# A change to a kernel

A Trainium2 kernel in raw Bass. Each change is traced through the code before it is run; then its result is given, and at the end why.

## The inputs

From the reference program:

~~~python
D_MODEL = 1024
BATCH = 1
SEQ = 512
DEPTH = 2
DEC_BATCH = 1
DEC_SEQ = 64
PAST_LEN = 512
CHUNK = 64
NORM_EPS = 1e-6
GLA_HEADS = 4
GLA_DV = D_MODEL // 2 // GLA_HEADS
GLA_DK = GLA_DV // 2
GLA_K = GLA_HEADS * GLA_DK
GLA_V = GLA_HEADS * GLA_DV
GLA_LR = 16
GLA_GATE_NORMALIZER = 16.0
RWKV_N = 64
RWKV_C = D_MODEL // 2
RWKV_HEADS = RWKV_C // RWKV_N
RWKV_W_LR = 64
RWKV_A_LR = 64
RWKV_G_LR = 128
RWKV_GN_EPS = 64e-5
GLA_COLS = 2 * GLA_K + 2 * GLA_V + GLA_LR
RWKV_COLS = 3 * RWKV_C + RWKV_W_LR + RWKV_A_LR + RWKV_G_LR
IN_COLS = GLA_COLS + RWKV_COLS
MIX_WIDTH = GLA_V + RWKV_C
D_FF = 2816
CONV_W = 3
kernel_name = 'hymba_gla_rwkv7_convffn_stream_step'
_drawn_inputs = setup_inputs
def setup_inputs(seed: int = 0) -> dict:
    key = jax.random.key(seed)
    ks = jax.random.split(key, 30)
    f32 = jnp.float32
    def nrm(k, shape, s):
        return jax.random.normal(k, shape, f32) * s
    return {
        'x_prompt': nrm(ks[0], (BATCH, SEQ, D_MODEL), 1.0),
        'x_sample': nrm(ks[1], (DEC_BATCH, DEC_SEQ, D_MODEL), 1.0),
        'state_gla': nrm(ks[2], (DEPTH, DEC_BATCH, GLA_HEADS, GLA_DK, GLA_DV), 0.1),
        'state_rwkv': nrm(ks[3], (DEPTH, DEC_BATCH, RWKV_HEADS, RWKV_N, RWKV_N), 0.1),
        'state_rwkv_shift': nrm(ks[4], (DEPTH, DEC_BATCH, RWKV_COLS), 1.0),
        'cache_ffn_conv': nrm(ks[5], (DEPTH, DEC_BATCH, CONV_W - 1, D_FF), 1.0),
        'norm_mix': 1.0 + nrm(ks[6], (DEPTH, D_MODEL), 0.02),
        'w_in': nrm(ks[7], (DEPTH, D_MODEL, IN_COLS), D_MODEL ** -0.5),
        'gla_gate_w2': nrm(ks[8], (DEPTH, GLA_LR, GLA_K), GLA_LR ** -0.5),
        'gla_gate_b': nrm(ks[9], (DEPTH, GLA_K), 0.1),
        'gla_norm_w': 1.0 + nrm(ks[10], (DEPTH, GLA_DV), 0.02),
        'rwkv_mu': jax.random.uniform(ks[11], (DEPTH, RWKV_COLS), f32),
        'rwkv_w0': nrm(ks[12], (DEPTH, RWKV_C), 0.5),
        'rwkv_w2': nrm(ks[13], (DEPTH, RWKV_W_LR, RWKV_C), 0.1),
        'rwkv_a0': nrm(ks[14], (DEPTH, RWKV_C), 0.1),
        'rwkv_a2': nrm(ks[15], (DEPTH, RWKV_A_LR, RWKV_C), 0.1),
        'rwkv_g2': nrm(ks[16], (DEPTH, RWKV_G_LR, RWKV_C), RWKV_G_LR ** -0.5),
        'rwkv_k_k': 0.85 + nrm(ks[17], (DEPTH, RWKV_C), 0.05),
        'rwkv_k_a': 1.0 + nrm(ks[18], (DEPTH, RWKV_C), 0.05),
        'rwkv_r_k': nrm(ks[19], (DEPTH, RWKV_HEADS, RWKV_N), 0.1),
        'rwkv_ln_w': 1.0 + nrm(ks[20], (DEPTH, RWKV_C), 0.02),
        'rwkv_ln_b': nrm(ks[21], (DEPTH, RWKV_C), 0.01),
        'w_out': nrm(ks[22], (DEPTH, MIX_WIDTH, D_MODEL), MIX_WIDTH ** -0.5),
        'norm_ffn': 1.0 + nrm(ks[23], (DEPTH, D_MODEL), 0.02),
        'ffn_w_up': nrm(ks[24], (DEPTH, D_MODEL, 2 * D_FF), D_MODEL ** -0.5),
        'ffn_conv_w': nrm(ks[25], (DEPTH, CONV_W, D_FF), CONV_W ** -0.5),
        'ffn_conv_b': nrm(ks[26], (DEPTH, D_FF), 0.01),
        'ffn_w_down': nrm(ks[27], (DEPTH, D_FF, D_MODEL), D_FF ** -0.5),
        'norm_final': 1.0 + nrm(ks[28], (D_MODEL,), 0.02),
    }
def setup_inputs(seed=0):
    import zlib
    import numpy as np
    out = dict(_drawn_inputs(seed))
    spreads = {}
    factors = {'gla_norm_w': 4.079,
     'rwkv_k_k': 14.052,
     'rwkv_ln_w': 5.299,
     'rwkv_ln_b': 21.455,
     'ffn_conv_b': 6.909,
     'norm_final': 7.498}
    for name, (base, spread) in spreads.items():
        noise = np.random.default_rng([zlib.crc32(name.encode()), seed]).standard_normal(out[name].shape)
        drawn = base * np.exp(spread * noise) if base else spread * noise
        out[name] = __import__('jax').numpy.asarray(drawn.astype(out[name].dtype))
    for name, factor in factors.items():
        out[name] = (out[name] * factor).astype(out[name].dtype)
    return out
~~~

## The kernel

This version passes the check below. Parts that the changes do not touch are left out, as marked.

~~~python
from contextlib import ExitStack
import concourse.bass as bass
from concourse import mybir
F32 = mybir.dt.float32
F32R = mybir.dt.float32r
BF16 = mybir.dt.bfloat16
ALU = mybir.AluOpType
ACT = mybir.ActivationFunctionType
P = 128
D = 1024
SEQ = 512
DEC = 64
DEPTH = 2
TOK = SEQ + DEC
C = 64
HT = TOK // 2
NCH = TOK // C
KT = D // P
# ... lines 19 to 22 left out
NP = RC // P
GLA_COLS = 2 * GK + 2 * GV + 16
RWKV_COLS = 3 * RC + 256
RT = RWKV_COLS // P
# ... lines 27 to 31 left out
FT = F // P // HALVES
# ... lines 33 to 37 left out
ROWS_A, ROWS_B = {}, {}
# ... lines 39 to 44 left out
NA = _n
# ... lines 46 to 50 left out
PAIRS = dict(rwkv=0, gla=RT // 2, out=RT // 2 + GT // 2, ffn=RT // 2 + GT // 2 + KT // 2)
FFN_PAIRS = FT + KT // 2
# ... lines 53 to 66 left out
PRE_DV = ["zc", "zg", "lr", "kk0", "kk1", "cum0", "kk2", "cum1", "kk3", "cum2", "cum3", "nl0", "nm0", "nl1", "nm1", "mx0",
# ... lines 68 to 75 left out
PE_F = ["gram", "tok", "L1A", "L1B", "L2A", "L2B", "L3A", "L3B", "L4A", "L4B", "L5A", "L5B"]
# ... lines 77 to 101 left out
def program(nc, x_prompt, x_sample, state_gla, state_rwkv, state_rwkv_shift, cache_ffn_conv,
# ... lines 103 to 106 left out
    with ExitStack() as ctx:
        def sb(name, shape, dt=F32, scope=ctx):
            return scope.enter_context(nc.sbuf_tensor(name, shape, dt))
        def sem(name):
            return ctx.enter_context(nc.semaphore(name))
        x = sb("x", [P, KT, TOK])
        ident = sb("ident", [P, P])
# ... lines 114 to 125 left out
        rows_g = sb("rows_g", [(2 * DEPTH + 1) * KT, P])
        gains = sb("gains", [P, (2 * DEPTH + 1) * KT])
        nrs = sb("nrs", [P, TOK])
        tsum = sb("tsum", [P, 5])
        trs = sb("trs", [P, 5])
        one_mu = sb("one_mu", [P, RT])
        scal = sb("scal", [P, 3])
# ... lines 133 to 143 left out
        raw = [sb(f"raw{s}", [P, FT * P]) for s in range(2)]
        whi = [sb(f"whi{s}", [P, FT * P], F32R) for s in range(2)]
        wlo = [sb(f"wlo{s}", [P, FT * P], F32R) for s in range(2)]
# ... lines 147 to 154 left out
        staged = flat[:, 0:3 * NP * C].rearrange("p (a h t) -> p a h t", a=3, h=NP)
# ... lines 156 to 172 left out
        tok = [cut([P, 2, 3, 2, C]) for _ in range(2)]
# ... lines 174 to 202 left out
        with ExitStack() as s2:
            xin = sb("xin", [P, 5, D], scope=s2)
        yout = xin
        RW = sb("RW", [P, RT + 2 * NP, TOK])
        R, KK, KA = RW[:, 0:RT], RW[:, RT:RT + NP], RW[:, RT + NP:RT + 2 * NP]
        cum = sb("cum", [P, NP, NCH * CP])
        G = sb("G", [P, GT, TOK])
        cg = sb("cg", [P, 2, NCH * CP])
# ... lines 211 to 213 left out
        PS = [ctx.enter_context(nc.psum_tensor(f"ps{i}", [P, 1024], F32)) for i in range(4)]
        def bank(b):
            return PS[b // 2][:, 512 * (b % 2):512 * (b % 2) + 512]
        gr = [bank(0), bank(1)]
        tk = [bank(2), bank(3)]
        zb, gb, pb = bank(4), bank(6), bank(7)
# ... lines 220 to 231 left out
        def pcol(name, j=0, n=1):
            at, _ = ROWS_A[name] if name in ROWS_A else (NA + ROWS_B[name][0], 0)
            return par[:, at + j:at + j + n]
        def gain(c, k):
            at = c // 2 + (c % 2) * DEPTH if c < 2 * DEPTH else 2 * DEPTH
            return gains[:, at * KT + k:at * KT + k + 1]
        x_loaded = [sem(f"x_loaded{b}") for b in range(5)]
        t_sum, t_rs, t_diag, t_wide = sem("t_sum"), sem("t_rs"), sem("t_diag"), sem("t_wide")
        rows_loaded = sem("rows_loaded")
        small_loaded = sem("small_loaded")
        wlr_loaded, wlr_scaled = sem("wlr_loaded"), sem("wlr_scaled")
        states_loaded = sem("states_loaded")
        w_loaded = [sem(f"w_loaded{s}") for s in range(2)]
        w_hi = [sem(f"w_hi{s}") for s in range(2)]
        w_lo = [sem(f"w_lo{s}") for s in range(2)]
        tile_done = [sem(f"tile_done{s}") for s in range(2)]
        psum_free = [sem(f"psum_free{s}") for s in range(2)]
        consts = sem("consts")
        x_turned = sem("x_turned")
        x_copied = sem("x_copied")
        par_turned = sem("par_turned")
        par_ready = sem("par_ready")
        n_sq = sem("n_sq")
        n_acc = sem("n_acc")
        n_sum = sem("n_sum")
        n_rs = sem("n_rs")
        n_t = sem("n_t")
        gains_loaded, gains_turned, gains_ready = sem("gains_loaded"), sem("gains_turned"), sem("gains_ready")
        n_hi = sem("n_hi")
        n_lo = sem("n_lo")
        r_scaled, r_own, r_pad, r_out = sem("r_scaled"), sem("r_own"), sem("r_pad"), sem("r_out")
        silu_done = sem("silu_done")
        pre_pe = sem("pre_pe")
        pre_act = sem("pre_act")
        pre_dve = sem("pre_dve")
        st_pe = sem("st_pe")
        st_dve = sem("st_dve")
        pe_f, ac_f, dv_f, po_f = sem("pe_f"), sem("ac_f"), sem("dv_f"), sem("po_f")
# ... lines 270 to 274 left out
        po_s = sem("po_s")
# ... lines 276 to 287 left out
        def pre(order, l, name):
            return l * len(order) + order.index(name) + 1
        def nth(order, n, name):
            return n * len(order) + order.index(name) + 1
# ... lines 292 to 297 left out
        BLOCKS = [(0, DEC)] + [(DEC + P * b, P) for b in range(SEQ // P)]
        @block.sync
        def _(sp):
            def load(s, k, dst, src):
                sp.wait_ge(w_lo[s], k)
                sp.dma_start(dst, src).then_inc(w_loaded[s], 16)
            def in_tile(l, s, k, col):
                load(s, k, raw[s][:, 0:KT * P].rearrange("p (k m) -> p k m", m=P),
                     w_in[l].rearrange("(k p) c -> p k c", p=P)[:, :, bass.ds(col, P)])
            def x_block(b):
                t0, w = BLOCKS[b]
                src = x_sample[0] if b == 0 else x_prompt[0, t0 - DEC:t0 - DEC + w, :]
# ... lines 310 to 316 left out
            for l in range(0, DEPTH):
# ... lines 318 to 387 left out
                for g, (sh, co) in enumerate(((shift_s, conv_s), (shift_p, conv_p))):
# ... lines 389 to 393 left out
            for n in range(len(Y_ACT)):
                for done, (b, half) in ((y_act, Y_ACT[n]), (y_dve, Y_DVE[n])):
                    t0, w = BLOCKS[b]
                    cc = slice(half * HALF, (half + 1) * HALF)
                    dst = y_sample[0, :, cc] if b == 0 else y_prompt[0, t0 - DEC:t0 - DEC + w, cc]
# ... lines 399 to 401 left out
            sp.wait_ge(stored, 64 * DEPTH)
            sp.wait_ge(states_out, 128 * DEPTH)
        @block.gpsimd
        def _(po):
            e = nc.gpsimd
            n = 0
            def const(ins):
# ... lines 409 to 411 left out
                po.wait_ge(consts, n)
# ... lines 413 to 415 left out
            const(e.memset(ident[:, :], 1.0))
            keep(ident[:, :], [[1, P]], 0, -1)
            keep(ident[:, :], [[-1, P]], 0, 1)
            for j, value in enumerate((EPS, 10 * LN2, GN_EPS)):
                const(e.memset(scal[:, j:j + 1], value))
            const(e.memset(mean128[:, :], 1.0 / 128))
            const(e.memset(tsum[:, :], 1.0))
# ... lines 423 to 431 left out
            def masks(hp):
                h = slice(64 * hp, 64 * hp + 64)
# ... lines 434 to 441 left out
                for m, step, sign in ((m_bd, -1, 1), (m_be, 1, -1)):
                    own = m[h, :]
                    keep(own, [[step, C]], -1, sign)
                    v = own.rearrange("p (b j) -> p b j", j=32)
                    keep(v, [[-32, 2], [0, 32]], 0, 1)
                    keep(v, [[32, 2], [0, 32]], 31, -1)
            def split(s, k, width):
                po.wait_ge(w_hi[s], k + 1)
                e.tensor_tensor(wlo[s][:, 0:width], raw[s][:, 0:width], whi[s][:, 0:width].bitcast(F32),
                                ALU.subtract).then_inc(w_lo[s], 1)
            def spare_split(k):
                po.wait_ge(w_hi[0], k + 1)
                e.tensor_tensor(spare_lo[:, :], raw[0][:, 0:KT * P], spare_hi[:, :].bitcast(F32),
                                ALU.subtract).then_inc(w_lo[0], 1)
            masks(0)
# ... lines 457 to 463 stand in the diff
                    po.wait_ge(pre_act, pre(PRE_AC, l, f"bi{p}"))
                    for b in range(2):
                        e.tensor_tensor(rest_lo[b], G[:, 8 + p, b * HT:(b + 1) * HT], rest_hi[b].bitcast(F32),
                                        ALU.subtract).then_inc(po_b, 1)
                for it in range(1 if l == 0 else 0, RT // 2):
                    for s in range(2):
                        split(s, turn(s, l, PAIRS["rwkv"] + it), KT * P)
                for it in range(0, GT // 2):
                    for s in range(2):
# ... lines 473 to 478 stand in the diff
                    n = l * NCH + j
                    for X, N in ((0, "A"), (1, "B")):
                        po.wait_ge(dv_f, nth(DV_F, n, "E"))
                        e.tensor_tensor(DET[1][:, X, :, 1, :], DET[0][:, X, :, 0, :],
                                        ident2[:, :].unsqueeze(1).broadcast_to([P, 2, C]), ALU.add).then_inc(po_f, 1)
                def group(g):
                    c0, w = GROUPS[g][0] * C, GROUPS[g][1] * C
                    return l * len(GROUPS) + g, slice(c0, c0 + w)
                def finish_o(g):
                    m, cc = group(g)
                    po.wait_ge(silu_done, (l + 1) * NP)
                    po.wait_ge(dv_o, l * len(GROUPS) + g + 1)
                    e.tensor_tensor(G[:, 4:8, cc], G[:, 4:8, cc], G[:, 8:12, cc], ALU.mult).then_inc(po_o, 1)
                def finish_y(g):
                    m, cc = l * N_Y + g, group(g)[1]
                    po.wait_ge(pre_act, pre(PRE_AC, l, "g3"))
                    po.wait_ge(dv_y, nth(DV_Y, m, "yn3"))
# ... lines 496 to 511 stand in the diff
                        stage(i + 2)
                    if i >= 1 and i % 2 == 1:
                        finish_o(i // 2)
                        if i >= 3:
                            finish_y(i // 2 - 1)
                spare_split(turn(0, l, PAIRS["out"] + 1))
                split(1, turn(1, l, PAIRS["out"] + 1), KT * P)
                for it in range(2, KT // 2):
                    for s in range(2):
                        split(s, turn(s, l, PAIRS["out"] + it), KT * P)
                for h in range(0, HALVES):
                    for it in range(0, FT):
                        for s in range(2):
                            split(s, turn(s, l, PAIRS["ffn"] + h * FFN_PAIRS + it), KT * P)
                    for it in range(0, KT // 2):
                        for s in range(2):
                            split(s, turn(s, l, PAIRS["ffn"] + h * FFN_PAIRS + FT + it), FT * P)
        @block.tensor
        def _(pe):
# ... lines 531 to 548 left out
            def passes(s, hi, lo, kt, kts, spare=False):
                wh = (spare_hi if spare else whi[s])[:, kt * P:(kt + 1) * P]
                wl = (spare_lo if spare else wlo[s])[:, kt * P:(kt + 1) * P]
                for lhsT, rhs, a, z in ((wh, hi[:, kt], kt == 0, False), (wh, lo[:, kt], False, False),
                                        (wl, hi[:, kt], False, kt == kts - 1)):
                    mm = both(PS[s], lhsT, rhs, a, z)
                return mm
            def dense(s, k, hi, lo, kts, ready=None, first=0, step=1, spare=False):
                pe.wait_ge(w_lo[s], k + 1)
                pe.wait_ge(psum_free[s], k)
                for kt in range(kts):
                    if ready is not None:
                        pe.wait_ge(ready, first + step * (kt + 1))
# ... lines 562 to 577 stand in the diff
                    pe.wait_ge(t_diag, b + 1)
                    for t in range(t0, t0 + w, C):
                        mm = e.matmul(PS[2][:, t:t + C], mean128[0:w, :], diag[0:w, b, t - t0:t - t0 + C], start=True, stop=True)
                mm.then_inc(t_wide, 1)
            def turn_out(b, half):
                t0, w = BLOCKS[b]
                for k in range(KT // 2):
                    mm = e.transpose(bank(UNITS[b, half])[0:w, k * P:(k + 1) * P], xg[:, half * KT // 2 + k, t0:t0 + w],
                                     ident[:, :])
                mm.then_inc(y_turned, 1)
            def norm_sum(c):
                pe.wait_ge(n_acc, c * (KT + 1))
                both(nsum, mean128[:, :], nacc, True, True).then_inc(n_sum, 1)
            for l in range(0, DEPTH):
                dense(0, turn(0, l, PAIRS["rwkv"]), xh, xl, KT, n_lo, l * NORMS * KT)
                pe.wait_ge(rows_loaded, (l + 1) * 16 * N_ROWS)
                if l == 0:
                    pe.wait_ge(gains_ready, 1)
                else:
                    pe.wait_ge(rows_copied, 2 * l)
                e.transpose(PS[3][:, 0:NA], rows_a[:, :], ident[0:NA, 0:NA])
                e.transpose(PS[3][:, NA:NA + NB], rows_b[:, :], ident[0:NB, 0:NB]).then_inc(par_turned, 1)
                if l > 0:
                    norm_sum(l * NORMS)
                def act(name):
                    pe.wait_ge(pre_act, pre(PRE_AC, l, name))
                def dve(name):
                    pe.wait_ge(pre_dve, pre(PRE_DV, l, name))
# ... lines 606 to 609 left out
                for t in range(1, RT):
                    if l == 0 and t == 1:
                        pe.wait_ge(w_lo[1], 1)
# ... lines 613 to 628 left out
                    if 3 <= t < 7:
# ... lines 630 to 637 left out
                        for tt in (slice(0, 512), slice(512, TOK)):
# ... lines 639 to 682 left out
                def front(sem_, order, j, name):
                    pe.wait_ge(sem_, nth(order, l * NCH + j, name))
                back = glas = front
                def gram(j):
# ... lines 687 to 700 left out
                    mm.then_inc(pe_f, 1)
                def tokens(j):
# ... lines 703 to 708 left out
                    mm.then_inc(pe_f, 1)
                def level(j, hp, k):
# ... lines 711 to 732 left out
                    mm.then_inc(pe_f, 1)
# ... lines 734 to 954 left out
                def out_half(s, b, kts):
                    groups = l * len(GROUPS) + (3 if b == 0 else len(GROUPS))
                    if b == 0 and 0 in kts:
                        pe.wait_ge(w_lo[s], turn(s, l, PAIRS["out"]) + 1)
# ... lines 959 to 962 left out
                    own = slice(b * HT, (b + 1) * HT)
# ... lines 964 to 1003 left out
                for h in range(HALVES):
# ... lines 1005 to 1012 left out
                    for it in range(0, KT // 2):
                        for s in range(2):
# ... lines 1015 to 1017 left out
                            if l == DEPTH - 1 and h == 1 and 2 * it + s == KT - 2:
                                pe.wait_ge(rows_copied, 2 * DEPTH)
# ... lines 1020 to 1022 left out
                            if first and h == 1:
                                pe.wait_ge(r_own, (l + 1) * RT * 2)
                                e.transpose(PS[3][0:2 * RT, 0:P], last_rows[:, :, :].rearrange("p a b -> p (a b)"), ident[:, :])
                                e.transpose(PS[3][0:4 * (F // P), P:2 * P],
                                            last_conv[:, :, :].rearrange("p a b -> p (a b)"), ident[:, :])\
                                 .then_inc(rows_turned, 1)
            c = DEPTH * NORMS - 1
            pe.wait_ge(n_acc, (c + 1) * (KT + 1))
            pe.wait_ge(psum_free[1], turn(1, DEPTH - 1, PAIRS["ffn"] + (HALVES - 1) * FFN_PAIRS + FT + KT // 2))
            for b, (t0, w) in enumerate(BLOCKS):
                mm = e.matmul(bank(3)[:, b:b + 1], nacc[:, t0:t0 + P], mean128[:, 0:1], start=True, stop=True)
# ... lines 1034 to 1043 left out
        def _(ac):
            e = nc.scalar
            def norm(c):
                ac.wait_ge(n_sum, c)
                e.activation(by_half(nrs[:, :]), acc(nsum), ACT.Ln, scale=1.0 / KT, bias=scal[:, 0:1])\
                 .then_inc(n_rs, 1)
                ac.wait_ge(n_rs, 2 * c + 1)
                e.activation(nrs[:, :], nrs[:, :], ACT.Exp, scale=-0.5).then_inc(n_rs, 1)
            def split(s, k, width=KT * P):
                ac.wait_ge(w_loaded[s], 16 * k + 16)
                e.activation(whi[s][:, 0:width], raw[s][:, 0:width], ACT.Copy).then_inc(w_hi[s], 1)
            def tile(s, k, width=KT * P):
                ac.wait_ge(tile_done[s], k + 1)
                if width:
                    split(s, k + 1, width)
            def scaled_hi(c, k):
                e.activation(xh[:, k, :], x[:, k, :], ACT.Copy, scale=gain(c, k)).then_inc(n_hi, 1)
# ... lines 1061 to 1064 left out
            def spare_split(k):
                ac.wait_ge(w_loaded[0], 16 * k + 16)
                e.activation(spare_hi[:, :], raw[0][:, 0:KT * P], ACT.Copy).then_inc(w_hi[0], 1)
            def added(l, pair, c, width, after, rows=False, ready=False):
                for k in range(KT):
                    s, it = k % 2, k // 2
                    own = turn(s, l, pair + it)
                    ac.wait_ge(tile_done[s], own + 1)
                    nxt = width if k < KT - 2 else after
                    if nxt and k < KT - 1 and not (ready and k == 0):
                        split(s, own + 1, nxt)
                    if c is not None:
                        ac.wait_ge(psum_free[s], own + 1)
                        if c < 2 * DEPTH:
                            scaled_hi(c, k)
                        else:
                            square(c, k)
                            e.activation(xg[:, k, :], x[:, k, :], ACT.Copy, scale=gain(c, k)).then_inc(n_t, 1)
                    if nxt and k == KT - 1:
                        split(s, own + 1, nxt)
                    if c is not None and c < 2 * DEPTH:
                        square(c, k)
                    if rows and k == 2:
                        ac.wait_ge(rows_turned, l + 1)
                        ac.wait_ge(stored, l * 64)
                        e.activation(rowout[0:2 * RT, 0, :], PS[3][0:2 * RT, 0:P], ACT.Copy).then_inc(rows_copied, 1)
                        e.activation(rowout[0:4 * (F // P), 1, :], PS[3][0:4 * (F // P), P:2 * P], ACT.Copy)\
                         .then_inc(rows_copied, 1)
            ac.dma_start(rows_g[0:DEPTH * KT, :], norm_mix.rearrange("l (k p) -> (l k) p", p=P)).then_inc(gains_loaded, 16)
            ac.dma_start(rows_g[DEPTH * KT:2 * DEPTH * KT, :], norm_ffn.rearrange("l (k p) -> (l k) p", p=P))\
# ... lines 1095 to 1115 stand in the diff
            e.activation(nrs[:, :], PS[2][:, 0:TOK], ACT.Copy).then_inc(n_rs, 2)
            for l in range(0, DEPTH):
                def pe_(name):
                    ac.wait_ge(pre_pe, pre(PRE_PE, l, name))
                def dve(name):
                    ac.wait_ge(pre_dve, pre(PRE_DV, l, name))
                def mine(name):
                    ac.wait_ge(pre_act, pre(PRE_AC, l, name))
                def cells(ap):
                    return ap.rearrange("p (c t) -> p c t", t=CP)[:, :, 1:CP]
                def decays(p):
                    if p == 0:
                        dve("cum3")
                    e.activation(pair3(T[p][:, 0:TOK]), cells(cum[:, p, :]), ACT.Exp, scale=KAPPA).then_inc(pre_act, 1)
                    mine(f"pi{p}")
                    e.activation(cum[:, p, :], cum[:, p, :], ACT.Exp, scale=-KAPPA).then_inc(pre_act, 1)
                def round_rows(p, ready, name, free):
# ... lines 1133 to 1138 left out
                    for b, part in enumerate("hi"):
                        e.activation(rest_hi[b], G[:, 8 + p, b * HT:(b + 1) * HT], ACT.Copy).then_inc(pre_act, 1)
                ac.wait_ge(tile_done[0], turn(0, l, PAIRS["rwkv"]) + 1)
                split(0, turn(0, l, PAIRS["rwkv"]) + 1)
                if l > 0:
                    norm(l * NORMS)
                for t in range(0, RT):
# ... lines 1146 to 1153 left out
                    e.activation(T[2 + s][:, 0:TOK], T[s][:, 1:1 + TOK], ACT.Copy, scale=one_mu[:, j:j + 1]).then_inc(r_own, 1)
                    e.activation(last_rows[:, :, j:j + 1], T[s][:, 64:TOK + 1:SEQ].unsqueeze(2), ACT.Copy).then_inc(r_own, 1)
# ... lines 1156 to 1161 left out
                    if 3 <= t < 7:
# ... lines 1163 to 1166 left out
                        e.activation(cells(cum[:, p, :]), pair3(PS[2][:, 0:TOK]), ACT.Sigmoid,
                                     bias=pcol("w0", p)).then_inc(pre_act, 1)
                        pe_(f"a{p}")
                        e.activation(KA[:, p, :], PS[3][:, 0:TOK], ACT.Sigmoid, bias=pcol("a0", p)).then_inc(pre_act, 1)
# ... lines 1171 to 1176 left out
                    if t == 11:
                        for p in range(NP):
                            dve(f"mx{p}")
                            e.activation(G[:, 8 + p, :], G[:, 8 + p, :], ACT.Ln, scale=float(2 ** 26)).then_inc(pre_act, 1)
                    if t == 12:
                        for p in range(NP):
                            mine(f"ln{p}")
                            e.activation(G[:, 8 + p, :], G[:, 8 + p, :], ACT.Exp, scale=-0.5, bias=scal[:, 1:2])\
# ... lines 1185 to 1188 left out
                def copy_gate(p):
                    dve(f"pl{p}")
                    pe_(f"g{p}")
                    e.activation(gate[:, p, :], PS[3][:, 0:TOK], ACT.Copy).then_inc(pre_act, 1)
                def bonus_bias(p):
                    dve(f"bv{p}")
                    e.activation(T[p][:, 0:TOK], T[p][:, 0:TOK], ACT.Identity, bias=pcol("ln_b", p)).then_inc(pre_act, 1)
                for t in range(0, GT):
                    s = t % 2
                    tile(s, turn(s, l, PAIRS["gla"] + t // 2))
                    if t == 0:
# ... lines 1200 to 1202 left out
                        for q in range(2):
                            dve(f"az{q}")
                            e.activation(G[:, 5 + 2 * q, :], G[:, 5 + 2 * q, :], ACT.Exp, scale=-1.0).then_inc(pre_act, 1)
# ... lines 1206 to 1208 left out
                    if t == 2:
                        for q in range(2):
                            mine(f"ez{q}")
                            e.activation(G[:, 5 + 2 * q, :], G[:, 5 + 2 * q, :], ACT.Ln, bias=1.0).then_inc(pre_act, 1)
                    if t in (4, 5):
                        q = t - 4
                        dve(f"sc{q}")
                        e.activation(pair3(Ei[:, q, :]), cells(cg[:, q, :]), ACT.Exp, scale=-1.0 / 16).then_inc(pre_act, 1)
                        mine(f"ei{q}")
                        e.activation(cg[:, q, :], cg[:, q, :], ACT.Exp, scale=1.0 / 16).then_inc(pre_act, 1)
# ... lines 1219 to 1230 left out
                def step(sem_, order, j, name):
                    ac.wait_ge(sem_, nth(order, l * NCH + j, name))
                def copy_tokens(j):
                    step(pe_f, PE_F, j, "tok")
                    e.activation(tok[j % 2].rearrange("p x a h t -> p x (a h t)"),
                                 PS[1].rearrange("p (x n) -> p x n", x=2)[:, :, 0:6 * C], ACT.Copy).then_inc(ac_f, 1)
                def copy_powers(j, hp, k):
                    step(pe_f, PE_F, j, f"L{k}" + "AB"[hp])
                    src = gr[hp][:, 0:4 * C].rearrange("p (x c t) -> p x c t", x=2, c=2)
                    if k < 4:
                        e.activation(DET[k % 2][:, hp, :, 0:3:2, :], src, ACT.Copy).then_inc(ac_f, 1)
                    else:
                        e.activation(DET[k % 2][:, hp, :, 2, :], src[:, :, 1, :], ACT.Copy).then_inc(ac_f, 1)
                def copy_carried(i):
                    if i != 1:
                        step(pe_b, PE_B, i, "Zc")
                        e.activation(Zc.rearrange("p (h x) t -> p h (x t)", h=2),
                                     PS[0].rearrange("p (h n) -> p h n", h=2)[:, :, 0:2 * C], ACT.Copy).then_inc(ac_b, 1)
                def copy_carried_y(i):
                    if i != 1:
                        step(pe_b, PE_B, i, "Yc")
                        e.activation(Yc[:, :, :], pair3(gb[:, 0:4 * C]), ACT.Copy).then_inc(ac_b, 1)
                def copy_back(i, name, dst, src):
                    step(pe_b, PE_B, i, name)
                    e.activation(dst, pair3(src), ACT.Copy).then_inc(ac_b, 3 if i == 1 and name == "Z1" else 1)
# ... lines 1256 to 1258 left out
                def square_o(g):
# ... lines 1260 to 1262 left out
                    for q in ("oE", "oO"):
                        ac.wait_ge(ac_g, nth(AC_G, l * NCH + sum(GROUPS[g]) - 1, q))
# ... lines 1265 to 1282 left out
                def round_stat(name):
# ... lines 1284 to 1289 left out
                    if kind == "m":
                        ac.wait_ge(dv_a, nth(DV_A, l * NCH + sum(GROUPS[g]) - 1, "Y"))
# ... lines 1292 to 1295 left out
                    for b in range(2):
                        src = R[:, 2 * b:2 * b + 2, cc] if kind == "m" else \
                            pair3(SQ[:, int(kind == "o"), b * 2 * w:(b + 1) * 2 * w], w)
                        e.activation(pair3(rest_hi[b][:, 0:2 * w], w), src, ACT.Copy).then_inc(ac_r, 1)
                def log_o(g):
                    m, cc, w = group(g)
                    ac.wait_ge(pe_o, m + 1)
                    e.activation(SQ[:, 1, 0:NP * w], pb[:, 0:NP * w], ACT.Ln, bias=scal[:, 0:1]).then_inc(ac_o, 1)
                def log_y(g):
                    m, cc, w = group_y(g)
                    ac.wait_ge(pe_y, nth(PE_Y, m, "yvar"))
                    e.activation(SQ[:, 0, 0:NP * w], pb[:, 0:NP * w], ACT.Ln, bias=scal[:, 2:3]).then_inc(ac_y, 1)
                def rstd_o(g):
                    m, cc, w = group(g)
                    ac.wait_ge(ac_o, nth(AC_O, m, "oln"))
                    e.activation(SQ[:, 1, 0:NP * w], SQ[:, 1, 0:NP * w], ACT.Exp, scale=-0.5).then_inc(ac_o, 1)
                def rstd_y(g):
                    m, cc, w = group_y(g)
                    ac.wait_ge(ac_y, nth(AC_Y, m, "yln"))
                    e.activation(SQ[:, 0, 0:NP * w], SQ[:, 0, 0:NP * w], ACT.Exp, scale=-0.5).then_inc(ac_y, 1)
                def mixed_o(g):
# ... lines 1317 to 1321 left out
                    e.activation(mh[:, 0:4, cc], G[:, 4:8, cc], ACT.Copy).then_inc(mo_hi, 1)
                def mixed_y(g):
# ... lines 1324 to 1328 left out
                    e.activation(mh[:, 4:8, cc], R[:, 0:4, cc], ACT.Copy).then_inc(my_hi, 1)
# ... lines 1330 to 1332 left out
                def log_chunk(name, src, dst):
                    ac.wait_ge(pe_e, nth(PE_E, l, "v" + name))
                    e.activation(dst, pair3(src), ACT.Ln, bias=scal[:, 2:3]).then_inc(ac_e, 1)
                for i in range(-1, LAST):
# ... lines 1337 to 1372 left out
                    e.activation(gtok[:, :], gb[:, 0:6 * C], ACT.Copy).then_inc(ac_g, 1)
# ... lines 1374 to 1381 left out
                    for hp in range(2):
                        e.activation(G[:, 4 + hp:7 + hp:2, bass.ds(j * C, C)], pair3((zb, gb)[hp][:, 0:2 * C]), ACT.Copy)\
# ... lines 1384 to 1390 left out
                seventh, eighth = slice((LAST - 1) * C, LAST * C), slice(LAST * C, TOK)
# ... lines 1392 to 1404 left out
                e.activation(stat[:, :], stat[:, :], ACT.Exp, scale=-0.5).then_inc(ac_e, 1)
# ... lines 1406 to 1410 left out
                split(0, turn(0, l, PAIRS["ffn"]) + 1)
                norm(l * NORMS + 1)
                def widen_tile(h, it, next_width):
# ... lines 1414 to 1421 left out
                    e.activation(cv[:, :], up[:, 0:2 + TOK], ACT.Identity, scale=pcol("conv_w", f), bias=pcol("conv_b", f))\
# ... lines 1423 to 1427 left out
                    e.activation(HH(it), hf[:, :], ACT.Copy).then_inc(f_hi, 1)
                def HH(it):
                    return hh[:, it, :] if isinstance(it, int) else hh[:, bass.ds(it, 1), :].squeeze(1)
                for h in range(HALVES):
# ... lines 1432 to 1435 left out
                    added(l, PAIRS["ffn"] + h * FFN_PAIRS + FT, (l + 1) * NORMS if last_half else None, FT * P,
                          0 if last_half and l == DEPTH - 1 else KT * P, last_half)
            c = DEPTH * NORMS
            ac.wait_ge(y_sum, 1)
            e.activation(trs[:, :], bank(3)[:, 0:5], ACT.Ln, scale=1.0 / KT, bias=scal[:, 0:1]).then_inc(y_rs, 1)
            ac.wait_ge(y_rs, 1)
            e.activation(trs[:, :], trs[:, :], ACT.Exp, scale=-0.5).then_inc(y_rs, 1)
            ac.wait_ge(y_rs, 2)
            for unit in Y_ACT:
                (b, half), (t0, w) = unit, BLOCKS[unit[0]]
                ac.wait_ge(y_turned, list(UNITS).index(unit) + 1)
                e.activation(yout[0:w, b, half * HALF:(half + 1) * HALF], bank(UNITS[unit])[0:w, :], ACT.Copy,
                             scale=trs[0:w, b:b + 1]).then_inc(y_act, 1)
# ... lines 1449 to 1459 stand in the diff
                e.scalar_tensor_tensor(out=xl[:, k, :], in0=x[:, k, :], scalar=gain(c, k),
                                       in1=xh[:, k, :].bitcast(F32), op0=ALU.mult, op1=ALU.subtract).then_inc(n_lo, 1)
            def clear_squares():
                e.memset(nacc, 0.0).then_inc(n_acc, 1)
            def add_square(c, k, s):
                dv.wait_ge(n_sq, (c - 1) * KT + k + 1)
                dv.wait_ge(n_acc, (c - 1) * (KT + 1) + k + 1)
                e.scalar_tensor_tensor(out=nacc, in0=nacc, scalar=1.0, in1=nsq[s], op0=ALU.mult, op1=ALU.add).then_inc(n_acc, 1)
# ... lines 1468 to 1473 stand in the diff
            dv.wait_ge(consts, N_CONSTS)
            for l in range(0, DEPTH):
                dv.wait_ge(par_turned, l + 1)
                e.tensor_copy(par[:, :], PS[3][:, 0:NA + NB]).then_inc(par_ready, 1)
                dv.wait_ge(par_ready, l * 4 + 1)
                e.tensor_scalar(one_ka[:, :], pcol("k_a", 0, NP), -1.0, 1.0, ALU.mult, ALU.add).then_inc(par_ready, 1)
                e.tensor_scalar(r_k64[:, :], pcol("r_k", 0, NP), 64.0, None, ALU.mult).then_inc(par_ready, 1)
                e.tensor_scalar(one_mu[:, :], pcol("mu", 0, RT), -1.0, 1.0, ALU.mult, ALU.add).then_inc(par_ready, 1)
                mu, shift = ROWS_A["mu"][0], ROWS_A["shift"][0]
                def pe_(name):
                    dv.wait_ge(pre_pe, pre(PRE_PE, l, name))
                def act(name):
                    dv.wait_ge(pre_act, pre(PRE_AC, l, name))
                def mine(name):
                    dv.wait_ge(pre_dve, pre(PRE_DV, l, name))
                e.memset(cum[:, :, :].rearrange("p a (c t) -> p a c t", t=CP)[:, :, :, 0], 0.0).then_inc(pre_dve, 1)
                e.memset(cg[:, :, :].rearrange("p a (c t) -> p a c t", t=CP)[:, :, :, 0], 0.0).then_inc(pre_dve, 1)
                at = l * KT
                dv.wait_ge(wlr_loaded, 16 * (l + 1))
                e.tensor_tensor(wlr[:, :, 0:LR], wlr[:, :, 0:LR],
                                gains[:, at:at + KT].unsqueeze(2).broadcast_to([P, KT, LR]), ALU.mult).then_inc(wlr_scaled, 1)
                def cells(ap):
                    return ap.rearrange("p (c t) -> p c t", t=CP)[:, :, 1:CP]
                def low_rank():
                    pe_("lr")
                    e.tensor_tensor(by_half(G[:, 7, :]), acc(PS[2]), by_half(nrs[:, :]), ALU.mult).then_inc(pre_dve, 1)
# ... lines 1500 to 1519 left out
                def key(p):
                    row_of(4 + p)
                    e.tensor_scalar(KK[:, p, :], R[:, 4 + p, :], pcol("k_k", p), None, ALU.mult).then_inc(pre_dve, 1)
                def decay_sum(p):
                    act(f"w{p}")
                    mine("zc")
                    e.tensor_tensor_scan(cum[:, p, :], restart[:, :], cum[:, p, :], 0.0, ALU.mult, ALU.add)\
                     .then_inc(pre_dve, 1)
                def key_norm(p):
                    pe_(f"n{p}")
                    e.tensor_scalar(by_half(G[:, 8 + p, :]), acc(PS[2 + p % 2]), 1e-24 / 64, None, ALU.max)\
                     .then_inc(pre_dve, 1)
                def key_rest(p):
                    act(f"ni{p}")
                    for b in range(2):
                        e.tensor_tensor(rest_lo[b], G[:, 8 + p, b * HT:(b + 1) * HT], rest_hi[b].bitcast(F32),
                                        ALU.subtract).then_inc(pre_dve, 1)
                def scale_key(p):
                    act(f"a{p}")
                    e.tensor_scalar(G[:, p, :], KA[:, p, :], pcol("k_a", p), one_ka[:, p:p + 1], ALU.mult, ALU.add)\
                     .then_inc(pre_dve, 1)
                    mine(f"ka{p}")
                    e.scalar_tensor_tensor(out=R[:, 4 + p, :], in0=R[:, 4 + p, :], scalar=1.0, in1=G[:, p, :],
                                           op0=ALU.mult, op1=ALU.mult).then_inc(pre_dve, 1)
                def nk(p):
                    act(f"kn{p}")
                    e.scalar_tensor_tensor(out=KK[:, p, :], in0=KK[:, p, :], scalar=1.0, in1=G[:, 8 + p, :],
                                           op0=ALU.mult, op1=ALU.mult).then_inc(pre_dve, 1)
                def b_vector(p):
                    mine(f"nk{p}")
                    e.scalar_tensor_tensor(out=KA[:, p, :], in0=KK[:, p, :], scalar=1.0, in1=KA[:, p, :],
                                           op0=ALU.mult, op1=ALU.mult).then_inc(pre_dve, 1)
                def rk(p):
                    row_of(p)
                    mine(f"b{p}")
                    e.scalar_tensor_tensor(out=G[:, 8 + p, :], in0=R[:, p, :], scalar=r_k64[:, p:p + 1], in1=R[:, 4 + p, :],
                                           op0=ALU.mult, op1=ALU.mult).then_inc(pre_dve, 1)
                def b_tilde(p):
                    act(f"pi{p}")
                    mine(f"b{p}")
                    e.scalar_tensor_tensor(out=KA[:, p, :], in0=KA[:, p, :], scalar=1.0, in1=T[p][:, 0:TOK],
                                           op0=ALU.mult, op1=ALU.mult).then_inc(pre_dve, 1)
                def k_tilde(p):
                    mine(f"rk{p}")
                    e.scalar_tensor_tensor(out=R[:, 4 + p, :], in0=R[:, 4 + p, :], scalar=1.0, in1=T[p][:, 0:TOK],
                                           op0=ALU.mult, op1=ALU.mult).then_inc(pre_dve, 1)
                def a_tilde(p):
                    act(f"pp{p}")
                    v = cum[:, p, :].rearrange("p (c t) -> p c t", t=CP)
                    e.scalar_tensor_tensor(out=pair3(KK[:, p, :]), in0=pair3(KK[:, p, :]), scalar=-1.0,
                                           in1=v[:, :, 0:C], op0=ALU.mult, op1=ALU.mult).then_inc(pre_dve, 1)
                def r_tilde(p):
                    e.scalar_tensor_tensor(out=pair3(R[:, p, :]), in0=pair3(R[:, p, :]), scalar=1.0, in1=cells(cum[:, p, :]),
                                           op0=ALU.mult, op1=ALU.mult).then_inc(pre_dve, 1)
                def last_decays(p):
                    e.tensor_copy(Plast[:, p, :], cum[:, p, C::CP]).then_inc(pre_dve, 1)
                def logits(q):
                    z, az = G[:, 4 + 2 * q, :], G[:, 5 + 2 * q, :]
                    pe_(f"l{q}")
                    e.tensor_scalar(z, PS[2 + q][:, 0:TOK], pcol("gate_b", q), None, ALU.add).then_inc(pre_dve, 1)
                    mine(f"z{q}")
                    e.scalar_tensor_tensor(out=az, in0=z, scalar=-1.0, in1=z, op0=ALU.mult, op1=ALU.max)\
                     .then_inc(pre_dve, 1)
                def gate_sums():
                    for q in range(2):
                        act(f"lz{q}")
                        e.scalar_tensor_tensor(out=cells(cg[:, q, :]), in0=pair3(G[:, 4 + 2 * q, :]), scalar=0.0,
                                               in1=pair3(G[:, 5 + 2 * q, :]), op0=ALU.min, op1=ALU.subtract)\
                         .then_inc(pre_dve, 1)
                    for q in range(2):
                        mine(f"cg{q}")
                        e.tensor_tensor_scan(cg[:, q, :], restart[:, :], cg[:, q, :], 0.0, ALU.mult, ALU.add)\
                         .then_inc(pre_dve, 1)
                def bonus(p):
                    pe_(f"b{p}")
                    mine(f"kt{p}")
                    e.tensor_tensor(by_half(T[p][:, 0:TOK]), acc(PS[2]), by_half(R[:, 8 + p, :]), ALU.mult)\
                     .then_inc(pre_dve, 1)
                def gla_scaled(q):
# ... lines 1599 to 1601 left out
                    e.scalar_tensor_tensor(out=pair3(G[:, q, :]), in0=pair3(G[:, q, :]), scalar=0.125, in1=cells(cg[:, q, :]),
                                           op0=ALU.mult, op1=ALU.mult).then_inc(pre_dve, 1)
                    e.scalar_tensor_tensor(out=G[:, 2 + q, :], in0=G[:, 2 + q, :], scalar=1.0, in1=Ei[:, q, :],
                                           op0=ALU.mult, op1=ALU.mult).then_inc(pre_dve, 1)
                    e.tensor_copy(EgL[:, q, :], cg[:, q, C::CP]).then_inc(pre_dve, 1)
# ... lines 1607 to 1686 left out
                def step(sem_, order, j, name):
                    dv.wait_ge(sem_, nth(order, l * NCH + j, name))
                def mask_inverse(j):
                    step(pe_f, PE_F, j, "gram")
                    det = DET[0].rearrange("p h x c t -> p (h x) c t")
                    e.tensor_tensor(det[:, :, 0, :], PS[0].rearrange("p (a b t) -> p a b t", a=4, b=2)[:, :, 0, C:2 * C],
                                    m_be[:, :].unsqueeze(1).broadcast_to([P, NP, C]), ALU.mult).then_inc(dv_f, 1)
                    e.tensor_tensor(DET[0][:, :, :, 2, :],
                                    PS[1].rearrange("p (h n) -> p h n", h=2)[:, :, 6 * C:8 * C]
                                    .rearrange("p h (x t) -> p h x t", x=2),
                                    m_bd[:, :].unsqueeze(1).unsqueeze(1).broadcast_to([P, 2, 2, C]), ALU.mult).then_inc(dv_f, 1)
# ... lines 1698 to 1743 left out
                def mask_scores(j):
                    step(pe_g, PE_G, j, "scores")
                    e.tensor_tensor(scm[:, :, :], pair3(gb[:, 384:512]),
                                    m_gram[:, 0, 0:C].unsqueeze(1).broadcast_to([P, 2, C]), ALU.mult).then_inc(dv_g, 1)
# ... lines 1748 to 1769 left out
                def stat_rest(name):
# ... lines 1771 to 1773 left out
                    for b in range(2):
                        src = R[:, 2 * b:2 * b + 2, cc] if kind == "m" else \
                            pair3(SQ[:, int(kind == "o"), b * 2 * w:(b + 1) * 2 * w], w)
                        e.tensor_tensor(pair3(rest_lo[b][:, 0:2 * w], w), src, pair3(rest_hi[b][:, 0:2 * w], w).bitcast(F32),
                                        ALU.subtract).then_inc(dv_r, 1)
# ... lines 1779 to 1790 left out
                def mixed_o(g):
                    m, cc, w = group(g)
                    dv.wait_ge(mo_hi, m + 1)
                    e.tensor_tensor(ml[:, 0:4, cc], G[:, 4:8, cc], mh[:, 0:4, cc].bitcast(F32), ALU.subtract).then_inc(mo_lo, 1)
                def mixed_y(g):
                    m, cc, w = group(g)
                    dv.wait_ge(my_hi, m + 1)
                    e.tensor_tensor(ml[:, 4:8, cc], R[:, 0:4, cc], mh[:, 4:8, cc].bitcast(F32), ALU.subtract).then_inc(my_lo, 1)
# ... lines 1799 to 1908 left out
                def widen(h):
                    for it in range(0, FT):
                        t = (l * HALVES + h) * FT + it
                        f = h * FT + it
                        t0, t1 = (turn(s, l, PAIRS["ffn"] + h * FFN_PAIRS + it) + 1 for s in range(2))
# ... lines 1914 to 1919 left out
                        dv.wait_ge(tile_done[0], t0)
# ... lines 1921 to 1927 left out
                        dv.wait_ge(psum_free[0], t0)
                        for r in range(2):
                            e.tensor_copy(last_conv[:, r:4:2, f:f + 1], up[:, 64 + r:580:SEQ + 2].unsqueeze(2)).then_inc(f_dve, 1)
# ... lines 1931 to 1978 left out
~~~

## The check

Each version is built for the chip and then run in the instruction-level simulator with its race detector on. The run must end, and the outputs must be finite and agree with the reference within bounds. A version can fail by a data race, a semaphore race, a deadlock, NaN or inf, wrong values, a read of memory that it has not written, or a refusal by the build. The simulator fills memory that was never written with NaN and refuses most reads of bytes that still belong to an earlier tile.

## Change 1, to the kernel above

~~~diff
--- before.py
+++ after.py
@@ -457,7 +457,6 @@
             split(0, 0, KT * P)
             po.wait_ge(w_lo[0], 1)
             masks(1)
-            split(1, 0, KT * P)
             assert n == N_CONSTS, n
             for l in range(0, DEPTH):
                 def bonus_rest(p):
@@ -473,6 +472,16 @@
                         split(s, turn(s, l, PAIRS["gla"] + it), KT * P)
                         if 2 * it + s in (3, 5, 8, 11):
                             bonus_rest((3, 5, 8, 11).index(2 * it + s))
+                def stage(j):
+                    cc = slice(j * C, (j + 1) * C)
+                    if j == 0:
+                        for name in ("kt3", "bt3", "ke1"):
+                            po.wait_ge(pre_dve, pre(PRE_DV, l, name))
+                    else:
+                        po.wait_ge(pe_f, nth(PE_F, l * NCH + j - 1, "tok"))
+                    e.tensor_copy(staged[:, 0], KA[:, :, cc]).then_inc(po_s, 1)
+                    e.tensor_copy(staged[:, 1:3].rearrange("p a h t -> p (a h) t"), R[:, 4:12, cc]).then_inc(po_s, 1)
+                stage(0)
                 for s in range(2):
                     split(s, turn(s, l, PAIRS["out"]), KT * P)
                 def start_inverse(j):
@@ -496,16 +505,6 @@
                     e.tensor_tensor(R[:, 0:4, cc], R[:, 0:4, cc], BV[:, :, cc], ALU.add).then_inc(po_y, 1)
                     po.wait_ge(po_y, nth(PO_Y, l * (N_Y - 1) + g, "yb"))
                     e.tensor_tensor(R[:, 0:4, cc], R[:, 0:4, cc], gate[:, :, cc], ALU.mult).then_inc(po_y, 1)
-                def stage(j):
-                    cc = slice(j * C, (j + 1) * C)
-                    if j == 0:
-                        for name in ("kt3", "bt3", "ke1"):
-                            po.wait_ge(pre_dve, pre(PRE_DV, l, name))
-                    else:
-                        po.wait_ge(pe_f, nth(PE_F, l * NCH + j - 1, "tok"))
-                    e.tensor_copy(staged[:, 0], KA[:, :, cc]).then_inc(po_s, 1)
-                    e.tensor_copy(staged[:, 1:3].rearrange("p a h t -> p (a h) t"), R[:, 4:12, cc]).then_inc(po_s, 1)
-                stage(0)
                 for i in range(-1, LAST):
                     start_inverse(i + 1)
                     if i < LAST - 1:
@@ -562,16 +561,24 @@
                     mm = passes(s, hi, lo, kt, kts, spare)
                 mm.then_inc(tile_done[s], 1)
             pe.wait_ge(consts, N_IDENT)
-            pe.wait_ge(gains_loaded, 48)
-            e.transpose(PS[3][:, 0:(2 * DEPTH + 1) * KT], rows_g[:, :], ident[0:(2 * DEPTH + 1) * KT, 0:(2 * DEPTH + 1) * KT])\
-             .then_inc(gains_turned, 1)
+            def keep_warm(n):
+                for _ in range(n):
+                    e.matmul(bank(7)[:, 0:2 * P], ident[:, :], ident[:, :].unsqueeze(1).broadcast_to([P, 2, P]),
+                             start=True, stop=True)
             for b, (t0, w) in enumerate(BLOCKS):
+                if b in (0, 3):
+                    keep_warm(3 if b == 0 else 2)
+                if b == 1:
+                    pe.wait_ge(gains_loaded, 48)
+                    e.transpose(PS[3][:, 0:(2 * DEPTH + 1) * KT], rows_g[:, :], ident[0:(2 * DEPTH + 1) * KT, 0:(2 * DEPTH + 1) * KT])\
+                     .then_inc(gains_turned, 1)
                 pe.wait_ge(x_loaded[b], 16)
                 if b >= 3:
                     pe.wait_ge(x_copied, b - 2)
                 for k in range(KT):
                     mm = e.transpose(PS[b % 3][:, k * P:k * P + w], xin[0:w, b, k * P:(k + 1) * P], ident[0:w, 0:w])
                 mm.then_inc(x_turned, 1)
+            keep_warm(2)
             def spread_rstd():
                 pe.wait_ge(consts, N_EARLY)
                 for b, (t0, w) in enumerate(BLOCKS):
@@ -1095,21 +1102,31 @@
               .then_inc(gains_loaded, 16)
             ac.dma_start(rows_g[2 * DEPTH * KT:, :], norm_final.rearrange("(k p) -> k p", p=P)).then_inc(gains_loaded, 16)
             ac.wait_ge(consts, N_EARLY)
-            for b, (t0, w) in enumerate(BLOCKS):
-                if b == 3:
-                    split(0, 0)
+            def sum_squares(b):
+                t0, w = BLOCKS[b]
                 ac.wait_ge(x_loaded[b], 16)
                 if b > 0:
                     ac.wait_ge(t_sum, b)
                 e.activation(flat[0:w, 0:D], xin[0:w, b, :], ACT.Square, accum_out=tsum[0:w, b:b + 1]).then_inc(t_sum, 1)
-            ac.wait_ge(t_sum, len(BLOCKS))
-            e.activation(trs[:, :], tsum[:, :], ACT.Ln, scale=1.0 / D, bias=scal[:, 0:1]).then_inc(t_rs, 1)
+            def copy_half(b):
+                t0, w = BLOCKS[b]
+                ac.wait_ge(x_turned, b + 1)
+                e.activation(x[:, KT // 2:KT, t0:t0 + w],
+                             PS[b % 3][:, 512:1024].rearrange("p (k t) -> p k t", t=P)[:, :, 0:w], ACT.Copy)
+            for b in range(3):
+                sum_squares(b)
+            split(0, 0)
+            sum_squares(3)
+            copy_half(3)
+            copy_half(4)
             ac.wait_ge(gains_ready, 1)
             ac.wait_ge(x_copied, len(BLOCKS))
             for k in range(KT):
                 scaled_hi(0, k)
-                if k == 1:
-                    split(1, 0)
+            split(1, 0)
+            sum_squares(4)
+            ac.wait_ge(t_sum, len(BLOCKS))
+            e.activation(trs[:, :], tsum[:, :], ACT.Ln, scale=1.0 / D, bias=scal[:, 0:1]).then_inc(t_rs, 1)
             ac.wait_ge(t_rs, 1)
             e.activation(trs[:, :], trs[:, :], ACT.Exp, scale=-0.5).then_inc(t_rs, 1)
             ac.wait_ge(t_wide, 1)
@@ -1449,11 +1466,13 @@
         @block.vector
         def _(dv):
             e = nc.vector
-            dv.wait_ge(gains_turned, 1)
-            e.tensor_copy(gains[:, :], PS[3][:, 0:(2 * DEPTH + 1) * KT]).then_inc(gains_ready, 1)
             for b, (t0, w) in enumerate(BLOCKS):
+                if b == 2:
+                    dv.wait_ge(gains_turned, 1)
+                    e.tensor_copy(gains[:, :], PS[3][:, 0:(2 * DEPTH + 1) * KT]).then_inc(gains_ready, 1)
+                own = KT if b < 3 else KT // 2
                 dv.wait_ge(x_turned, b + 1)
-                e.tensor_copy(x[:, :, t0:t0 + w], PS[b % 3][:, :].rearrange("p (k t) -> p k t", t=P)[:, :, 0:w])\
+                e.tensor_copy(x[:, 0:own, t0:t0 + w], PS[b % 3][:, 0:own * P].rearrange("p (k t) -> p k t", t=P)[:, :, 0:w])\
                  .then_inc(x_copied, 1)
             def scaled_lo(c, k):
                 dv.wait_ge(n_hi, c * KT + k + 1)
@@ -1468,6 +1487,9 @@
             dv.wait_ge(x_copied, len(BLOCKS))
             for k in range(KT):
                 scaled_lo(0, k)
+            dv.wait_ge(w_hi[1], 1)
+            e.tensor_tensor(wlo[1][:, 0:KT * P], raw[1][:, 0:KT * P], whi[1][:, 0:KT * P].bitcast(F32),
+                            ALU.subtract).then_inc(w_lo[1], 1)
             dv.wait_ge(t_rs, 2)
             for b in range(len(BLOCKS)):
                 e.tensor_scalar(diag[:, b, :], ident[:, :], trs[:, b:b + 1], 128.0, ALU.mult, ALU.mult).then_inc(t_diag, 1)
~~~

### Trace

1. Hunks in order.
 - Pool: `split(1, 0, KT * P)` is removed (wlo[1], w_lo[1]).
 - Pool: `stage` and `stage(0)` move ahead of the first two "out" splits (staged, part of `flat`; po_s).
 - PE: `keep_warm` matmuls are added into bank(7); the gains transpose (PS[3], gains_turned) moves into trip b == 1.
 - ACT: square sums are reordered, with `sum_squares(4)` late. `copy_half(3)` and `copy_half(4)` are added (reading PS[0] and PS[1] columns 512:1024, writing x[:, 4:8]). `split(1, 0)` follows all the `scaled_hi`.
 - DVE: the gains copy moves to b == 2; the x copy shrinks to k = 0..3 for b = 3, 4.
 - DVE: the first wlo[1] subtraction is added, incrementing w_lo[1].

2. Does w_lo[1] now have two incrementers that can pass each other? DVE makes the first increment after `dv.wait_ge(w_hi[1], 1)`. Pool's first remaining one is split(1, 1), since for l = 0 the loop starts at it = 1, and it waits w_hi[1] >= 2. ACT raises that second count in `tile`, after tile_done[1] >= 1, which PE signals after it has waited w_lo[1] >= 1. The DVE increment therefore precedes Pool's. The reload of raw[1] also waits w_lo[1] >= 1. The operands are SBUF tensors, all starting at partition 0, so no mixed-quadrant input arises. The order is closed by `pe.wait_ge(w_lo[1], 1)`.

3. Does moving `stage(0)` block Pool or lose an order? It waits kt3, bt3 and ke1 on pre_dve. The gla splits are already issued by Pool at that point, and the out splits feed later PE work, so no cycle shows in the printed lines. The sources KA and R[:, 4:12] get their printed final updates from `b_tilde` and `k_tilde` on DVE, which those names cover. The wait given up is w_hi of the out tiles. The layout of `flat` is left out. rest_hi and rest_lo are used during the chunk loop, alongside staged, so those cannot share its bytes in the passing code. Nothing printed contradicts the move.

4. `keep_warm`: bank(7) is PS[3][:, 512:1024], of which 256 columns are written. The rhs [P, 2, P] gives 256 columns, within one bank. ident is complete by `pe.wait_ge(consts, N_IDENT)`. The gains transpose takes PS[3][:, 0:40], which is bank 6, so DVE's read of gains and a later keep_warm are in different banks. Every matmul has start=True, and the Trainium skill states that matmuls complete in program order. The junk is not read in any printed line before another write.

5. The start-up trips for deadlock.
 - b = 0: PE uses PS[0], giving x_turned 1. DVE copies all of k, giving x_copied 1.
 - b = 1: PE waits gains_loaded 48, transposes gains, then uses PS[1]. DVE reaches x_copied 2.
 - b = 2: PE uses PS[2]. DVE waits gains_turned, already issued by PE, copies gains and then x.
 - b = 3: PE waits x_copied >= 1 and uses PS[0]. DVE reads bank 0 and ACT reads bank 1.
 - b = 4: PE waits x_copied >= 2 and uses PS[1]. DVE reads bank 2 and ACT reads bank 3.
 
 No cycle: ACT reaches copy_half(3) with x_turned >= 4, which needs only DVE's first copy. The two engines stay in different banks.

6. `sum_squares(4)` now runs after the scaling. It reads xin, whose bytes RW reuses: xin has 20480 bytes per partition and RW has 22*576*4 = 50688. Can RW be written first? The row writers are left out. nrs is filled only after t_wide, which needs t_diag, t_rs 2 and t_sum 5, so a scaled row must come later. The t_sum waits still run 1, 2, 3, 4 before each next overwrite of flat, and t_sum 5 before the Ln. Other residents of flat at that moment are left out.

7. Now the new writes of x. In the old code DVE wrote all of x and every copy incremented x_copied. Now:
 `e.activation(x[:, KT // 2:KT, t0:t0 + w], PS[b % 3][:, 512:1024]..., ACT.Copy)`
 has no `.then_inc`. What orders it before the readers? On ACT, the lines after copy_half(4) are `ac.wait_ge(gains_ready, 1)` and `ac.wait_ge(x_copied, len(BLOCKS))`. Both semaphores are raised by DVE alone. x_copied = 5 covers blocks 0..2 fully, and blocks 3 and 4 only for k = 0..3.

8. By hand through `scaled_hi(0, k)`:
 - k = 0..3 read x[:, 0:4], all DVE's data, covered by x_copied 5.
 - k = 4 reads x[:, 4, 0:576]. Columns 320:448 come from copy_half(3) and 448:576 from copy_half(4). Between copy_half(4) and this read ACT has four activations and no wait on any ACT semaphore.
 - k = 7 reads the same two column ranges of x[:, 7], again with no wait.

 Does queue order close this? ACT's queue is strict FIFO, but issue is not completion. The Trainium skill's Vector page measures same-engine read-after-write without a semaphore as stale, including a ScalarE accumulator output used as the next op's scale. It also says that one intervening DVE op removed the staleness, so the four activations in between may well give right bytes on silicon. That is a timing observation, however, and not an ordering edge. This kernel elsewhere puts waits between dependent instructions of one engine: `ac.wait_ge(t_sum, b)` between overwrites of flat, `ac.wait_ge(n_rs, 2 * c + 1)` between Ln and Exp, `mine(f"pi{p}")` even before an in-place overwrite. The new pair has no such edge.

9. Do the other readers have one? DVE's `scaled_lo(0, k)` for k >= 4 waits n_hi >= k + 1 and x_copied 5. n_hi is incremented by scaled_hi, which comes after the copies on ACT. The copies themselves signal nothing, so this path leans on ACT completing in order. PE's dense(0) overwriting bank 1 and its first slot-1 matmuls overwriting bank 3 lean on the same n_hi to n_lo chain to follow copy_half's PSUM reads. The direct ACT read in step 8 lacks even that much.

10. Weighing: semaphore counts, banks and the moved stage all close on printed lines, apart from the unseen layout of flat. The place left open is x[:, 4:8, 320:576], written by an unsignalled ACT copy and read by later ACT activations with no wait. In simulated time the values would probably be right, so a race report is the more likely first failure than wrong values. If the detector counts ACT's queue order as ordering, the version would pass. The forecast is a data race on x at scaled_hi(0, 4).

Verdict before the run: it fails with a data race (chance of passing: 27 in 100).

### Result

The version failed with a data race.

~~~text
RaceCondition: Single-core race (core 0)
READ(x) without proper synchronization with prior op WRITE(x) which is Activation instruction #9, but this READ is only synchronized with Activation instructions through #6.
Prior Instruction I-16652 : ACT Activation wait:S[x_turned]>=4 out=[dt.float32@x_set+2624:[[4608, 128], [576, 4], [1, 128]]] in=[dt.float32@ps0_set+512:[[1024, 128], [1, 512]], 0, 1, 0] func=ActivationFunctionType.Copy 
Current Instruction I-16661 : ACT Activation out=[dt.float32r@xh_set+2304:[[4608, 128], [1, 576]]] in=[dt.float32@x_set+2304:[[4608, 128], [1, 576]], 0, dt.float32@gains_set+4:[[40, 128], [1, 1]], 0] func=ActivationFunctionType.Copy  update:S[n_hi]++1
~~~

## Trying a fix

Step 8 found this: Activation #9 is `copy_half(3)`, writing from x+2624 (k = 4, column 320), and I-16661 is `scaled_hi(0, 4)`. Here both `copy_half` writes get a completion count of their own, because sharing `x_copied` could satisfy PE's wait for 2 early.

~~~diff
--- before.py
+++ after.py
@@ -250,4 +250,5 @@
         x_turned = sem("x_turned")
         x_copied = sem("x_copied")
+        x_half = sem("x_half")
         par_turned = sem("par_turned")
         par_ready = sem("par_ready")
@@ -1113,5 +1114,6 @@
                 ac.wait_ge(x_turned, b + 1)
                 e.activation(x[:, KT // 2:KT, t0:t0 + w],
-                             PS[b % 3][:, 512:1024].rearrange("p (k t) -> p k t", t=P)[:, :, 0:w], ACT.Copy)
+                             PS[b % 3][:, 512:1024].rearrange("p (k t) -> p k t", t=P)[:, :, 0:w], ACT.Copy)\
+                 .then_inc(x_half, 1)
             for b in range(3):
                 sum_squares(b)
@@ -1120,4 +1122,5 @@
             copy_half(3)
             copy_half(4)
+            ac.wait_ge(x_half, 2)
             ac.wait_ge(gains_ready, 1)
             ac.wait_ge(x_copied, len(BLOCKS))
~~~

Only the two ACT copies raise `x_half`, so a count of 2 means both finished before any `scaled_hi`. DVE and PE inherit that order through `n_hi` and `n_lo`. The wait adds no cycle, since both copies are already issued, and costs one more semaphore. The remaining risk is a fault hidden by the first: `stage(0)` or the late `sum_squares(4)` may meet another resident of `flat` whose layout is left out. Chance of passing: 68 in 100.

The patched version passed the check.

The run confirms that the race report is gone and that no further fault stops the check; the patched version was not run on a chip. The patch cures the fault by completion and keeps the whole change. The wait stands before k = 0. `scaled_hi` for k = 0..3 reads nothing that `copy_half` writes, but `dense(0, ...)` starts at `n_lo` 1 and, as step 9 reads it, overwrites bank 1, which `copy_half(3)` reads. With the wait only before k = 4, the `n_hi` to `n_lo` chain of step 9 would still order that overwrite after that read. The forecast's risk in `flat` rested on left-out lines and did not show.

## Why change 1 failed

The deciding rule is the message's: ACT's queue order does not synchronize a read with its own earlier write. Before the change VectorE copied all of x, and ACT waited for all five counts. The Trainium skill says likewise that a same-engine read-after-write needs a semaphore. It measured that one intervening VectorE op removed the staleness; here five activations intervene, so harm on a chip is unclear and was not run.

The trace in hindsight. Step 8, building on step 7, decided it. The result settles the doubt left in step 10: the detector does not count ACT's queue order as ordering. Step 3 rested on the left-out layout of `flat`; the patched version keeps the moved `stage(0)` and passes. Step 9's second reliance, PE overwriting the PSUM that `copy_half` reads, is ordered for bank 1 and bank 3 alike: the first `n_hi` increment is on an ACT activation after both copies, and PE follows that through `n_lo`. Step 9's `scaled_lo` path for k >= 4 is ordered through `n_hi` too.

To carry over. When part of a signalled copy moves to another engine, check that its readers, those on the same engine included, are ordered after a count that shows the moved part complete, and that whatever overwrites its source is ordered after it too. The old semaphore's full count then covers only the part left behind.
